# A change to a kernel

A Trainium2 kernel in Tile. Each change is traced through the code before it is run; then its result is given, and at the end why.

## The inputs

From the reference program:

~~~python
D_MODEL = 1024
BATCH = 1
SEQ = 512
DEPTH = 1
DN_HEADS = 4
DN_HEAD_DIM = 128
DN_WIDTH = DN_HEADS * DN_HEAD_DIM
CONV_WIDTH = 4
CHUNK = 64
SWA_HEADS = 8
SWA_KV_HEADS = 2
SWA_GROUP = SWA_HEADS // SWA_KV_HEADS
SWA_HEAD_DIM = 64
SWA_WIDTH = SWA_HEADS * SWA_HEAD_DIM
SWA_KV_WIDTH = SWA_KV_HEADS * SWA_HEAD_DIM
WINDOW = 128
MIX_WIDTH = DN_WIDTH + SWA_WIDTH
IN_SIZES = (3 * DN_WIDTH, DN_WIDTH, DN_HEADS, DN_HEADS, SWA_WIDTH, SWA_KV_WIDTH, SWA_KV_WIDTH)
IN_COLS = sum(IN_SIZES)
N_EXPERTS = 32
TOP_K = 4
D_FF = D_MODEL
SWIGLU_ALPHA = 1.702
SWIGLU_LIMIT = 7.0
MOE_BLOCK = 128
EPS = 1e-6
NEG = -1e30
kernel_name = 'hybrid_deltanet_swa_moe_adaln'
_drawn_inputs = setup_inputs
def setup_inputs(seed: int = 0) -> dict:
    key = jax.random.key(seed)
    ks = jax.random.split(key, 24)
    L = DEPTH
    def nrm(k, shape, scale):
        return jax.random.normal(k, shape, jnp.float32) * scale
    dt = jnp.exp(jax.random.uniform(ks[8], (L, DN_HEADS), jnp.float32,
                                    math.log(1e-3), math.log(1e-1)))
    return {
        'x': nrm(ks[0], (BATCH, SEQ, D_MODEL), 1.0),
        'c': nrm(ks[1], (BATCH, D_MODEL), 1.0),
        'w_ada': nrm(ks[2], (L, D_MODEL, 6 * D_MODEL), 0.5 * D_MODEL ** -0.5),
        'b_ada': nrm(ks[3], (L, 6 * D_MODEL), 0.02),
        'norm1_w': 1.0 + nrm(ks[4], (L, D_MODEL), 0.02),
        'w_in': nrm(ks[5], (L, D_MODEL, IN_COLS), D_MODEL ** -0.5),
        'conv_w': nrm(ks[6], (L, CONV_WIDTH, 3 * DN_WIDTH), CONV_WIDTH ** -0.5),
        'a_log': jnp.log(jax.random.uniform(ks[7], (L, DN_HEADS), jnp.float32, 1.0, 16.0)),
        'dt_bias': dt + jnp.log(-jnp.expm1(-dt)),
        'dn_norm_w': 1.0 + nrm(ks[9], (L, DN_HEAD_DIM), 0.02),
        'q_norm_w': 1.0 + nrm(ks[10], (L, SWA_HEAD_DIM), 0.02),
        'k_norm_w': 1.0 + nrm(ks[11], (L, SWA_HEAD_DIM), 0.02),
        'sinks': nrm(ks[12], (L, SWA_HEADS), 1.0),
        'w_out': nrm(ks[13], (L, MIX_WIDTH, D_MODEL), MIX_WIDTH ** -0.5),
        'norm2_w': 1.0 + nrm(ks[14], (L, D_MODEL), 0.02),
        'w_router': nrm(ks[15], (L, D_MODEL, N_EXPERTS), D_MODEL ** -0.5),
        'b_router': nrm(ks[16], (L, N_EXPERTS), 0.01),
        'w_up': nrm(ks[17], (L, N_EXPERTS, D_MODEL, 2 * D_FF), D_MODEL ** -0.5),
        'b_up': nrm(ks[18], (L, N_EXPERTS, 2 * D_FF), 0.01),
        'w_down': nrm(ks[19], (L, N_EXPERTS, D_FF, D_MODEL), D_FF ** -0.5),
        'b_down': nrm(ks[20], (L, N_EXPERTS, D_MODEL), 0.01),
    }
def setup_inputs(seed=0):
    import zlib
    import numpy as np
    out = dict(_drawn_inputs(seed))
    spreads = {}
    factors = {'norm1_w': 5.3,
     'dn_norm_w': 6.733,
     'q_norm_w': 8.0,
     'k_norm_w': 8.0,
     'sinks': 44.136,
     'norm2_w': 11.554,
     'b_router': 21.733,
     'b_up': 48.695,
     'b_down': 177.061}
    for name, (base, spread) in spreads.items():
        noise = np.random.default_rng([zlib.crc32(name.encode()), seed]).standard_normal(out[name].shape)
        drawn = base * np.exp(spread * noise) if base else spread * noise
        out[name] = jnp.asarray(drawn.astype(out[name].dtype))
    for name, factor in factors.items():
        out[name] = (out[name] * factor).astype(out[name].dtype)
    return out
~~~

## The kernel

This version passes the check below. Parts that the changes do not touch are left out, as marked.

~~~python
from collections import defaultdict
from contextlib import ExitStack, nullcontext
import numpy as np
import concourse.bass as bass
import concourse.tile as tile
from concourse import mybir
from concourse._compat import with_exitstack
F32 = mybir.dt.float32
F32R = mybir.dt.float32r
I32 = mybir.dt.int32
U32 = mybir.dt.uint32
AF = mybir.ActivationFunctionType
OP = mybir.AluOpType
# ... lines 14 to 16 left out
P = 128
D = 1024
T = 512
NT = T // P
KT = D // P
NE = 32
# ... lines 23 to 32 left out
SLACK = 0.1
CONV_END = "V"
PR = {"swa": 1, "conv": 5, "cend": 4, "in": 4, "late": 1, "z": 2, "load": 1, "yS": 7, "fin": 3, "rt": 4, "yT": 3, "rec": 1, "oout": 2}
# ... lines 36 to 40 left out
SW = 256
NSTAT = 1
NB = [4] + [7, 5, 5, 4, 4, 4] + [3] * 9 + [2] * 14 + [1] * 2
NBMAX = max(NB)
SEQ = [4, 2, 3, 2, 4, 2, 2, 2, 3, 3, 3, 2, 4, 5, 2, 4, 3, 2, 2, 3, 2, 7, 2, 3, 3, 2, 5, 2, 2, 3, 1, 1]
ORDER = []
for _n in SEQ:
    ORDER.append(next(_r for _r in range(NE) if NB[_r] == _n and _r not in ORDER))
def _bonus(e):
    return np.where(e < NSTAT, 100000 * (NSTAT - e), 0)
LASTING = ("ID", "I64", "IOTA", "JADD64", "CAPR", "PIDX")
def _constants():
# ... lines 53 to 70 left out
    parts += [
        ("LT", p[:, None] < p[None, :]),
        ("IOTA", np.broadcast_to(np.arange(SW)[None, :], (P, SW))),
        ("TOKT", p[:, None] + P * np.arange(NT)[None, :] - T),
# ... lines 75 to 77 left out
        ("ROWT", T + p[:, None]),
# ... lines 79 to 82 left out
        ("CAPR", np.broadcast_to((32 * np.asarray(NB))[None, :], (P, NE))),
# ... lines 84 to 97 left out
class Flow:
# ... lines 99 to 107 left out
    def add(self, prio, gen):
        t = [prio, len(self.tasks), self.now, None, gen]
        self.tasks.append(t)
        self.step(t)
# ... lines 112 to 118 left out
    def start(self, t):
        at = max(t[2], self.free[t[3][0][0]])
        for tag in t[3][2:]:
# ... lines 122 to 124 left out
            if n >= 0:
                at = max(at, sorted(self.back[tag])[n])
        return at
    def run(self):
        while True:
# ... lines 130 to 133 left out
            for t in self.tasks:
# ... lines 135 to 141 left out
                at = self.start(t)
                if at is not None:
                    can.append((at, t))
            else:
                first = min(at for at, _ in can)
                at, t = min((c for c in can if c[0] <= first + SLACK), key=lambda c: (c[1][0], c[0], c[1][1]))
# ... lines 148 to 150 left out
                self.free[eng] = at + cost
                self.now = at + cost + self.LAT[eng]
                t[2] = at if t[3][0] == "D&" else self.now
                self.step(t)
@with_exitstack
def layer_kernel(ctx: ExitStack, tc: tile.TileContext, A, out, probe=None):
    nc = tc.nc
    V, S, G, TE = nc.vector, nc.scalar, nc.gpsimd, nc.tensor
# ... lines 159 to 163 left out
    const = ctx.enter_context(tc.tile_pool(name="const", bufs=1))
# ... lines 165 to 170 left out
    ce = early.enter_context(tc.tile_pool(name="ce", bufs=1, reuse_waits="tile"))
# ... lines 172 to 193 left out
    cst = const.tile([P, NLAST], F32, name="cst")
    cse = ce.tile([P, CST.shape[1] - NLAST], F32, name="cse")
    def C(name, a=0, b=None):
        o, w = COFF[name]
        t, o = (cst, o) if o < NLAST else (cse, o - NLAST)
        return t[:, o + a:o + (w if b is None else b)]
    ident = C("ID")
# ... lines 201 to 207 left out
    for i in range(NT):
# ... lines 209 to 216 left out
    small = ce.tile([P, 48], F32, name="small")
# ... lines 218 to 221 left out
    eps_t = ce.tile([P, 4], F32, name="eps_t")
# ... lines 223 to 225 left out
    TAGS = {"cv": 4, "hu": 3, "act": 3, "aT": 4}
    one = const.tile([P, 1], F32, name="one")
# ... lines 228 to 232 left out
        V.tensor_scalar(in_, in_, scale, eps, op0=OP.mult, op1=OP.add)
        S.activation(out_, in_, AF.Ln)
        S.activation(out_, out_, AF.Exp, scale=-0.5)
        V.tensor_tensor(tmp, out_, out_, op=OP.mult)
        V.scalar_tensor_tensor(tmp, tmp, -0.5, in_, op0=OP.mult, op1=OP.mult)
        V.scalar_tensor_tensor(out_, tmp, 1.5, out_, op0=OP.add, op1=OP.mult)
    cols = ce.tile([P, 83], F32, name="cols")
# ... lines 240 to 244 left out
    state = {}
    def behind(late, early):
        tc.add_manual_dep(late.ins, early.ins.name,
                          mybir.DependencyInfo(mybir.DependencyClass.NoSync, mybir.DependencyReason.DATA), reason="order")
    def high(x_, hi):
        S.copy(hi.bitcast(F32R), x_)
    def low(x_, hi, lo, eng):
        eng.tensor_tensor(lo.bitcast(F32R), x_, hi, op=OP.subtract)
        return hi.bitcast(F32R), lo.bitcast(F32R)
    def split(x_, hi, lo, eng):
        high(x_, hi)
        return low(x_, hi, lo, eng)
# ... lines 257 to 259 left out
    cact = ce.tile([P, 8], F32, name="cact")
    def silu_c():
        S.activation(cact, cols[:, 0:8], AF.Exp, scale=-1.0)
        V.tensor_scalar(cact, cact, 1.0, None, op0=OP.add)
        V.reciprocal(cact, cact)
        V.tensor_tensor(cact, cact, cols[:, 0:8], op=OP.mult)
    rstd = ce.tile([P, 3, NT], F32, name="rstd")
    ss1 = ce.tile([P, 2, NT], F32, name="ss1")
    hT = [wk("h", "hT", 8) for _ in range(KT)]
    for i in range(NT):
# ... lines 270 to 286 left out
    sc1 = ce.tile([P, 2, 8], F32, name="sc1")
    a1 = ce.tile([P, 8], F32, name="a1")
    hht = [big("hh", "hhi", 2).rearrange("p (k t) -> p k t", t=T) for _ in range(2)]
# ... lines 290 to 297 left out
    zt = [big("z", "sw", 2) for _ in range(2)]
    swt = [t[:, :1536].rearrange("p (i n) -> p i n", n=768) for t in zt]
    av = ce.tile([P, NT, 8], F32, name="av")
    wth = [t[:, 776 * j:776 * j + 776] for t in (big("q", "wth", 1), big("oS", "wth", 1)) for j in range(2)]
    wth += [wk("kv", "wth", 2, D)[:, :776] for _ in range(2)] + [wk("x", "wth", 4, D)[:, :776] for _ in range(2)]
# ... lines 303 to 328 left out
    def win_half(t, lo, hf, eng):
        hs = slice(D * hf, D * hf + D)
        h, l = split(t[:, hs], wk("x", "wih", 4, D), lo[:, hs], eng)
# ... lines 332 to 340 left out
    with tc.manual_schedule(engines={nc.vector.engine, nc.scalar.engine, nc.tensor.engine}):
        for k in range(KT + 1):
# ... lines 343 to 364 left out
            if k:
                for i in range(NT):
                    tok_mm(i, k - 1)
                mm3(tg[0:8], [w[:, 0:8] for w in wtok[k - 1]], hx[k - 1], k == 1, k == KT)
    flow = Flow({"a": 2, "d": 3, "s": 2, "o": 1, "cv": 4, "sv": 2, "x": 4, "r": 3, "m": 7, "L0": 1, "L1": 1, "lp": 6, "room": 2, "kv": 2, "sm": 2,
                 "qS": 2, "on": 2})
# ... lines 371 to 376 left out
    gb = ce.tile([P, NT, 2, 4], F32, name="gb")
    ea = ce.tile([P, 4], F32, name="ea")
    xa = ce.tile([P, NT, 4], F32, name="xa")
    mn = ce.tile([P, NT, 4], F32, name="mn")
    be = ce.tile([P, NT, 4], F32, name="be")
    gP = ce.tile([P, 2, 2, 8], F32, name="gP")
    egc = ce.tile([P, 2, 8], F32, name="egc")
    ekd = ce.tile([P, 2, 8], F32, name="ekd")
    dec = ce.tile([P, 2, 2, 8], F32, name="dec")
    def gates():
# ... lines 387 to 391 left out
        for i in range(NT):
# ... lines 393 to 395 left out
        V.tensor_copy(av, tt[:, 0:8 * NT].rearrange("p (i n) -> p i n", n=8))
        flow.give("s")
        yield "V", 0.15
        V.tensor_tensor(xa, av[:, :, 0:4], bc(small[:, None, 4:8], [P, NT, 4]), op=OP.add)
# ... lines 400 to 407 left out
        V.scalar_tensor_tensor(xa, xa, 0.0, mn, op0=OP.max, op1=OP.add)
        V.scalar_tensor_tensor(gb[:, :, 0, :], xa, -1.0, bc(ea[:, None, :], [P, NT, 4]), op0=OP.mult, op1=OP.mult)
        V.tensor_scalar(be, be, 1.0, None, op0=OP.add)
# ... lines 411 to 427 left out
        TE.matmul(pg2[:, 0:16], lhsT=C("UINC"), rhs=gl, start=True, stop=True)
        TE.matmul(pg2[:, 16:32], lhsT=C("USTR"), rhs=gl, start=True, stop=True)
        for hp in range(2):
            TE.matmul(pg2[:, 32 + 16 * hp:48 + 16 * hp], lhsT=bc(C("HPM", hp, hp + 1), [P, P]), rhs=gl, start=True, stop=True)
# ... lines 432 to 447 left out
        V.scalar_tensor_tensor(e, a, 0.0, e, op0=OP.min, op1=OP.subtract)
        yield "S", ts(T)
        S.activation(e, e, AF.Exp)
    def win(c0):
# ... lines 452 to 454 left out
        lo, ws = None, []
        for hf in range(2):
# ... lines 457 to 462 left out
            if lo is None:
                lo = slot("wl")
            h, l = low(t[:, hs], h, lo[:, hs], (V, G)[hf])
# ... lines 466 to 526 left out
    g2s = const.tile([P, 256], F32, name="g2s")
# ... lines 528 to 565 left out
    kS = const.tile([P, T], F32, name="kS")
    ssq = ce.tile([P, NT, 10], F32, name="ssq")
    rq = ce.tile([P, NT, 10], F32, name="rq")
    rt = ce.tile([P, NT, 10], F32, name="rt")
# ... lines 570 to 572 left out
        V.tensor_scalar(in_, in_, scale, eps, op0=OP.mult, op1=OP.add)
# ... lines 574 to 577 left out
        V.tensor_tensor(tmp, out_, out_, op=OP.mult)
        V.scalar_tensor_tensor(tmp, tmp, -0.5, in_, op0=OP.mult, op1=OP.mult)
        V.scalar_tensor_tensor(out_, tmp, 1.5, out_, op0=OP.add, op1=OP.mult)
    def swa_norms():
        for i in range(NT):
# ... lines 583 to 621 left out
    def swa_weights(i, kv):
        yield [("heads", i), ("late", 5)]
        k0 = 0 if i else P
        w = 256 - k0
# ... lines 626 to 628 left out
        for jj in range(2):
            yield "P", 0.0034 * w, "s"
            pl = bank("s", "ps_l")
            for j in range(2):
                TE.matmul(pl[:, 256 * j + k0:256 * j + 256], lhsT=qS[i][o, 2 * jj + j, :],
                          rhs=kS[o, P * (i - 1) + k0:P * (i + 1)], start=True, stop=True)
            for j in range(2):
                h = 2 * jj + j
                yield "V", tv(w)
                V.scalar_tensor_tensor(L[:, h, k0:], C("RELM", k0, 256), -(2.0 ** -(4 * kv + h + 1)),
                                       pl[:, 256 * j + k0:256 * j + 256], op0=OP.mult, op1=OP.add)
# ... lines 640 to 645 left out
        V.tensor_reduce(mx, L[:, :, k0:], axis=AX.X, op=OP.max)
        V.tensor_tensor(mx, mx, small[:, 8:16][:, hs], op=OP.max)
        V.tensor_scalar(nm, mx, -1.0, None, op0=OP.mult)
        for h in range(4):
            yield "S", ts(w)
            S.activation(L[:, h, k0:], L[:, h, k0:], AF.Exp, bias=nm[:, h:h + 1], accum_out=den[:, h:h + 1])
# ... lines 652 to 656 left out
        V.tensor_tensor(den, den, es, op=OP.add)
        V.reciprocal(den, den)
        for q in range(2):
            hh = slice(2 * q, 2 * q + 2)
            yield "G", tg_(2 * w)
            G.tensor_tensor(L[:, hh, k0:], L[:, hh, k0:], bc(den[:, hh, None], [P, 2, w]), op=OP.mult)
# ... lines 663 to 702 left out
    U64, ST64, I64 = (bc(C(n)[:, None, :], [P, 8, 64]) for n in ("U64", "ST64", "I64"))
    LV = [bc(C(f"LV{i}")[:, None, :], [P, 8, 64]) for i in range(6)]
    Vt, Kg, Kd, aq, Am, XTs = {}, {}, {}, {}, {}, {}
    nrm = ce.tile([P, 6, 2, 8], F32, name="nrm")
# ... lines 707 to 738 left out
        V.tensor_scalar(rqp, rqp, EPS, float(P), op0=OP.add, op1=OP.mult)
        flow.give("d")
        flow.mark("rq", p)
    def decay(p):
# ... lines 743 to 750 left out
        TE.matmul(pD, lhsT=C("USTR"), rhs=flat(Gm), start=True, stop=True)
# ... lines 752 to 792 left out
    def turned(p):
# ... lines 794 to 852 left out
        V.tensor_tensor(XT, Am[p], LV[0], op=OP.mult)
        yield "V", tv(M)
        V.tensor_tensor(XT, XT, I64, op=OP.add)
# ... lines 856 to 926 left out
    bcv, wo, y1 = {}, [], [[None, None] for _ in range(NT)]
    g2p = const.tile([P, 512], F32, name="g2p")
    h2d = dram.tile([ROWS, D], F32, name="h2d")
    ted = dram.tile([2 * NE * CAP, 1], F32, name="ted")
    sums = const.tile([P, 2, NT, NE], F32, name="sums")
    gsa, ohs = sums[:, 0], sums[:, 1]
    oha = kS.rearrange("p (i k e) -> p i k e", k=TOPK, e=NE)
    slots = const.tile([P, NT, 3, TOPK], F32, name="slots")
    ten = const.tile([P, SW], F32, name="ten")
# ... lines 936 to 944 left out
    def loads():
# ... lines 946 to 955 left out
        for i in range(NT):
# ... lines 957 to 1016 left out
    def out_delta(i):
        yield [("wod",), ("yS", i), ("oT", 2 * i + 1)]
        for hf in range(2):
# ... lines 1020 to 1026 left out
            flow.add(PR["rt"] - 1, out_end(i, hf, a))
# ... lines 1028 to 1034 left out
        V.tensor_tensor(yv, yv, tmp, op=OP.add)
# ... lines 1036 to 1038 left out
    def table(i, s0, pay, sels):
# ... lines 1040 to 1043 left out
        for k2 in range(2):
            sel.append(sels[k2]().rearrange("p (k s) -> p k s", k=2))
            for k in (2 * k2, 2 * k2 + 1):
                if s0:
                    V.tensor_scalar(sel[k2][:, k % 2], C("IOTA"), float(s0), slots[:, i, 0, k:k + 1], op0=OP.add, op1=OP.is_equal)
                else:
                    V.tensor_scalar(sel[k2][:, k % 2], C("IOTA"), slots[:, i, 0, k:k + 1], None, op0=OP.is_equal)
# ... lines 1051 to 1055 left out
    def router_bias():
        yield [("wr",), ("s2",)]
        s2c = ce.tile([P, KT], F32, name="s2c")
        state["sb"] = sb = ce.tile([P, NE], F32, name="sb")
        yield "P", 0.9, "s"
        pb = bank("s", "ps_sb")
        for k in range(KT):
            TE.matmul(pb[:, k:k + 1], lhsT=bcv["s2"][:, P * k:P * k + P], rhs=ident[:, 0:1], start=True, stop=True)
        yield "V", 0.15
        V.tensor_copy(s2c, pb[:, 0:KT])
        flow.give("s")
        yield "P", 0.9, "s"
        pb = bank("s", "ps_sb")
        for k in range(KT):
            TE.matmul(pb[:, 0:NE], lhsT=bc(s2c[:, k:k + 1], [P, P]), rhs=state["wr"][:, k, :], start=(k == 0), stop=(k == KT - 1))
        yield "V", 0.15
        V.tensor_tensor(sb, pb[:, 0:NE], small[:, 16:48], op=OP.add)
        flow.give("s")
        flow.mark("bias")
    def second_norm(i, ssb, h2):
        for hf in range(2):
            yield [("y", i, hf)]
            yield "S", ts(T), "s"
            S.activation(bank("s", "junk"), y1[i][hf], AF.Square, accum_out=ssb[:, hf:hf + 1])
            flow.give("s")
        yield "V", 0.12
        V.tensor_tensor(ssb[:, 0:1], ssb[:, 0:1], ssb[:, 1:2], op=OP.add)
        yield from newton(ssb[:, 2:3], ssb[:, 0:1], EPS, 1.0 / D, ssb[:, 3:4])
        flow.mark("rstd", i)
        yield [("h2T", i)]
        for hf in range(2):
            hs = slice(512 * hf, 512 * hf + 512)
            yield "V", tv(T)
            V.scalar_tensor_tensor(h2[:, hs], h2[:, hs], ssb[:, 2:3], bcv["s2"][:, hs], op0=OP.mult, op1=OP.add)
        yield "S", 0.1
        S.dma_start(h2d[P * i:P * i + P], h2)
        flow.give("x")
        see(f"h2_{i}", h2)
        flow.mark("h2", i)
    spare = []
    def rooms():
        yield [("oT", 7)]
        if "room" not in state:
            state["room"] = True
            t = big("z", "room", 2)
            spare.extend([[t[:, 512 * q:512 * q + 512] for q in (0, 1)], [t[:, 512 * q:512 * q + 512] for q in (2, 3)]])
        yield "N", 0.0, "room"
        return spare.pop(0)
    def leave(room):
        spare.append(room)
        flow.give("room")
    def route(i):
        xm = y1[i]
        yield [("y", i, 0), ("wr",), ("a2",)] + [("route", i - 2)] * (i > 1)
        yield "N", 0.0, "cv"
# ... lines 1111 to 1120 stand in the diff
        flow.add(PR["rt"] - 0.2 * i, second_norm(i, ssb, h2))
        room = yield from rooms()
        h2T = []
        for hf in range(2):
            hs = slice(512 * hf, 512 * hf + 512)
            yield [("y", i, hf)]
            yield "V", tv(T)
            V.tensor_tensor(h2[:, hs], xm[hf], bcv["a2"][:, hs], op=OP.mult)
            yield "P", 0.45, "s"
            pt = bank("s", "ps_h2T")
            for k in range(4):
                TE.transpose(pt[:, P * k:P * k + P], h2[:, 512 * hf + P * k:512 * hf + P * k + P], ident)
            yield "S", ts(T)
            t = room[hf]
            S.copy(t, pt)
            flow.give("s")
            h2T.append(t)
        flow.mark("h2T", i)
        wr = state["wr"]
        tag = "od"[i % 2]
        yield "P", 1.0, tag
        pr = bank(tag, "ps_rt")
        lgT, pos, pte = pr[:, 2 * NE:2 * NE + P], pr[:, NE:2 * NE], pr[:, SW:2 * SW]
        lg = pr[:, 0:NE]
        for z in range(2):
            for q in range(4):
                k = 2 * q + z
                TE.matmul(lgT[NE * q:NE * q + NE], lhsT=wr[:, k, :], rhs=h2T[k // 4][:, P * (k % 4):P * (k % 4) + P],
                          start=(z == 0), stop=(z == 1))
        leave(room)
        yield "V", 0.25
        V.tensor_copy(lTs, lgT)
        yield "P", 0.2
        for q in range(2):
            TE.matmul(lg, lhsT=lTs, rhs=C("I64", NE * q, NE * q + NE), start=(q == 0), stop=(q == 1))
        ix = ce.tile([P, 8], U32, name="ix", bufs=2)
        si4 = ce.tile([P, TOPK], I32, name="si4", bufs=2)
        yield [("rstd", i), ("bias",)]
        yield "V", 1.0
        V.scalar_tensor_tensor(lo, lg, ssb[:, 2:3], state["sb"], op0=OP.mult, op1=OP.add)
        V.max(v8, lo)
        V.max_index(ix, v8, lo)
        V.tensor_copy(i4, ix[:, 0:4])
        V.tensor_tensor(oh, bc(C("IOTA")[:, None, 0:NE], k3), bc(i4[:, :, None], k3), op=OP.is_equal)
        V.tensor_reduce(ohs[:, i], oh.rearrange("p k e -> p e k"), axis=AX.X, op=OP.add)
        V.tensor_scalar(g4[:, 4:5], v8[:, 0:1], -1.0, None, op0=OP.mult)
        flow.mark("chosen", i)
        yield "P", 0.2
        for q in range(i):
# ... lines 1170 to 1175 stand in the diff
        V.tensor_tensor(t3, oh, bc(pos[:, None, :], k3), op=OP.mult)
        V.tensor_reduce(slots[:, i, 0], t3, axis=AX.X, op=OP.add)
        V.tensor_copy(si4, slots[:, i, 0])
        V.tensor_scalar(si4, si4, P - 1, None, op0=OP.bitwise_and)
        V.tensor_scalar(slots[:, i, 2], si4, -1.0, C("TOKT", i, i + 1), op0=OP.mult, op1=OP.add)
        room = yield from rooms()
        yield "V", 1.6
        pay, sum_ = table(i, 0, pay, [lambda: room[0], lambda: room[1]])
        sum_(pte)
        leave(room)
        yield "V", 0.5
        V.tensor_reduce(gsa[:, i], pay[:, :, 1].rearrange("p k e -> p e k"), axis=AX.X, op=OP.add)
        if i == 0:
            V.tensor_copy(ten, pte)
        else:
            V.tensor_tensor(ten, ten, pte, op=OP.add)
        flow.mark("ten", i)
        yield [("h2", i)]
        flow.give(tag, "cv")
        flow.mark("route", i)
    stores = []
    def finish(i):
        yield [("route", i), ("bd",), ("g2",)]
        xm = y1[i]
        see(f"gs{i}", gsa[:, i])
        yield "V", 0.3, "sv"
        fin = wk("sv", "fin", 2)
        gs = fin[:, 0:3 * NE].rearrange("p (c e) -> p c e", e=NE)
        V.tensor_copy(gs[:, 0:3:2].bitcast(F32R), bc(gsa[:, i, None], [P, 2, NE]))
        V.tensor_tensor(gs[:, 1].bitcast(F32R), gsa[:, i], gs[:, 0], op=OP.subtract)
        gT = fin[:3 * NE, P:2 * P].bitcast(F32R)
        yield "P", 0.12, "s"
        pg = bank("s", "ps_gT")
        TE.transpose(pg[:3 * NE, 0:P], fin[:, 0:3 * NE], ident)
        yield "S", 0.3
        S.copy(gT, pg[:3 * NE, 0:P])
        flow.give("s")
        for hf in range(2):
            yield "P", 0.25, "s"
            pb = bank("s", "ps_bd")
            TE.matmul(pb, lhsT=gT, rhs=state["bdr"][:, 512 * hf:512 * hf + 512], start=True, stop=True)
            yield "V", tv(T), "cv"
            tmp = wk("cv", "bt", 4)
            V.tensor_tensor(tmp, pb, bcv["g2"][:, 512 * hf:512 * hf + 512], op=OP.mult)
            flow.give("s")
            yv = xm[hf]
            yield ("G", tg_(T)) if i < NT - 1 else ("V", tv(T))
            (G if i < NT - 1 else V).tensor_tensor(yv, yv, tmp, op=OP.add)
            flow.give("cv")
            if i < NT - 1:
                yield "G", 1.0
            stores.append((G if i < NT - 1 else S).dma_start(out[P * i:P * i + P, 512 * hf:512 * hf + 512], yv))
        flow.give("sv")
    def recur():
# ... lines 1230 to 1234 left out
        for n in range(8):
# ... lines 1236 to 1253 left out
            flow.add(PR["oout"], output(n, vn, Sst))
            if n < 7:
                Snew = ml2.tile([P, 4, P], F32, name="Sst")
                yield "P", 0.45, "d", "d"
                pS = [bank("d", "ps_s") for _ in range(2)]
# ... lines 1259 to 1279 left out
        for p in range(2):
            for hp in range(2):
                o = slice(64 * hp, 64 * hp + 64)
                TE.matmul(pA[o, P * p:P * p + P], lhsT=aq[p][o, n, :], rhs=vn[o, p, :], start=True, stop=True)
        pB = pA[:, 2 * P:]
        if n:
            for p in range(2):
                for hp in range(2):
                    TE.matmul(pB[64 * hp:64 * hp + 64, P * p:P * p + P], lhsT=qT[:, p, n, hp, :], rhs=Sst[:, 2 * p + hp, :],
                              start=True, stop=True)
        flow.mark("ob", n)
        on = ml2.tile([P, 2, P], F32, name="on")
        yield "S", ts(256)
        S.copy(on, pA[:, 0:256].rearrange("p (q e) -> p q e", e=P))
        if n:
            for p in range(2):
                yield "V", tv(P)
                V.scalar_tensor_tensor(on[:, p], pB[:, P * p:P * p + P], egc[:, p, n:n + 1], on[:, p], op0=OP.mult, op1=OP.add)
        flow.give("s")
        ssd = ml2.tile([P, 2], F32, name="ssd")
        osq = ml2.tile([P, 2, P], F32, name="osq")
        for p in range(2):
            yield "S", ts(P)
            S.activation(osq[:, p], on[:, p], AF.Square, accum_out=ssd[:, p:p + 1])
        yield [("rq", 0), ("rq", 1)]
        yield "V", 0.25
        V.tensor_scalar(ssd, ssd, 1.0 / P, None, op0=OP.mult)
        V.scalar_tensor_tensor(ssd, nrm[:, 5, :, n], EPS, ssd, op0=OP.mult, op1=OP.add)
        yield "S", 0.45
        S.activation(ssd, ssd, AF.Ln)
        S.activation(ssd, ssd, AF.Exp, scale=-0.5)
        for p in range(2):
            yield "V", tv(P)
            V.tensor_scalar(on[:, p], on[:, p], ssd[:, p:p + 1], None, op0=OP.mult)
        yield "P", 0.25, "s"
        pt = bank("s", "ps_oT")
        for p in range(2):
            TE.transpose(pt[:, P * p:P * p + P], on[:, p], ident)
        flow.give("on")
        yield [("z", h) for h in range(4)]
        yield "V", tv(256)
        V.tensor_tensor(state["oT"][:, :, ch], pt[:, 0:256].rearrange("p (h c) -> p h c", c=64), state["zT"][:, :, ch], op=OP.mult)
        flow.give("s")
        flow.mark("oT", n)
    ex = ce.tile([P, 3, NE], F32, name="ex")
    kr, perm = (ex[:, q] for q in (0, 1))
    cnt = const.tile([P, NE], F32, name="cnt")
    ec = const.tile([P, 8], F32, name="ec")
    eri = const.tile([NE, NE], I32, name="eri")
# ... lines 1329 to 1334 stand in the diff
    permc = ex[:, 1:3].rearrange("p c e -> p (c e)")
    def ranks():
        yield [("chosen", 2), ("oT", 7)]
        yield "N", 0.0, "d", "d"
        pa, pb = bank("d", "ps_cnt"), bank("d", "ps_cnt")
        for i in range(NT):
            yield [("chosen", i)]
            yield "P", 0.2
            TE.matmul(pa[:, 0:NE], lhsT=bc(one, [P, P]), rhs=ohs[:, i], start=(i == 0), stop=(i == NT - 1))
            for j in range(P // NE):
                TE.matmul(pb[NE * j:NE * j + NE, 0:1], lhsT=ohs[:, i], rhs=one, start=(i == 0), stop=(i == NT - 1))
        yield "V", 0.4
        V.scalar_tensor_tensor(kr, pa[:, 0:NE], float(NE), C("KROW"), op0=OP.mult, op1=OP.add)
        V.tensor_copy(ec[:, 1:2], pb[:, 0:1])
        V.scalar_tensor_tensor(ec[:, 0:1], ec[:, 1:2], float(NE), C("KCOL"), op0=OP.mult, op1=OP.add)
        flow.give("d", "d")
        yield "V", 0.6
        V.tensor_scalar(kr, kr, ec[:, 0:1], None, op0=OP.is_gt)
        V.tensor_reduce(ec[:, 2:3], kr, axis=AX.X, op=OP.add)
        for c in range(2):
            V.tensor_scalar(ex[:, 1 + c], C("IOTA", 0, NE), ec[:, 2:3], C("ISC", c, c + 1), op0=OP.is_equal, op1=OP.mult)
        flow.mark("perm")
        yield "P", 0.3, "d"
        pe = bank("d", "ps_er")
        TE.matmul(pe[:NE, 0:NE], lhsT=bc(C("PIDX")[:NE], [NE, NE]), rhs=perm[:NE], start=True, stop=True)
        TE.matmul(pe[:NE, NE:2 * NE], lhsT=bc(ec[:NE, 1:2], [NE, NE]), rhs=perm[:NE], start=True, stop=True)
        yield "S", 0.5
        S.copy(eri, pe[:NE, 0:NE])
        S.copy(cnti, pe[:NE, NE:2 * NE])
        S.copy(cnt[:NE], pe[:NE, NE:2 * NE])
        flow.give("d")
    def places():
        yield [("perm",)] + [("ten", i) for i in range(NT)]
        yield "P", 0.5, "d"
        pgi = bank("d", "ps_gi")
        for g in range(ngr):
            TE.matmul(pgi[:, NE * g:NE * g + NE], lhsT=ten[:, P * g:P * g + P], rhs=perm, start=True, stop=True)
        yield "V", 0.2
        V.tensor_scalar(gi.rearrange("p g e -> p (g e)"), pgi[:, :NE * ngr], C("ROWT"), None, op0=OP.add)
        flow.give("d")
        for w, n in pieces:
            yield "P", 0.9, "d"
            pv = bank("d", "ps_sl")[:, :2 * n * NE].rearrange("p (b c e) -> p b c e", c=2, e=NE)
            for b in range(n):
                for j in range(P // w):
                    TE.matmul(pv[w * j:w * j + w, b].rearrange("p c e -> p (c e)"), lhsT=ten[:, 64 * b:64 * b + w], rhs=permc,
                              start=True, stop=True)
            yield "S", 0.2
            S.copy(sg[w], pv[:, :, 1])
            yield "V", 0.6
            for b in range(n):
                V.tensor_scalar(si[w][:, b], pv[:, b, 0], float(P // w), C("JROW%d" % w, b % 2, b % 2 + 1), op0=OP.mult, op1=OP.add)
            flow.give("d")
    first.close()
    ml = early.enter_context(tc.tile_pool(name="ml", bufs=2, reuse_waits="tile"))
    once = ExitStack()
    lp = once.enter_context(tc.tile_pool(name="lp", reuse_waits="tile", bufs=1))
    n2q = lp.tile([P, 256], F32, name="n2q")
    G.dma_start(n2q, _ap(A["norm2_w"], 0, [[256, 4], [0, 32], [1, 256]]))
    state["LL"] = big("l1", "LL", 1)
    with tc.manual_schedule(engines={nc.vector.engine, nc.scalar.engine, nc.tensor.engine, nc.gpsimd.engine, nc.sync.engine}):
        columns(rows2, 32, 51)
        for i in range(NT):
            (V.tensor_copy if i % 2 else S.copy)(swt[i // 2][:, i % 2, 0:512], tq[i])
        for i in range(2):
            (V.tensor_copy if i % 2 else S.copy)(swt[i][:, :, 512:768], tkv[i].rearrange("p (i n) -> p i n", n=256))
        def chain(*tasks):
            for t in tasks:
                yield from t
        def swa():
            flow.add(PR["swa"], swa_norms())
            for i in range(NT):
                flow.add(PR["swa"], swa_heads(i))
                for kv in range(2):
                    flow.add(PR["swa"], swa_weights(i, kv))
                    flow.add(PR["swa"] - 1, swa_values(i, kv))
            yield [("norms",)]
        order = [(n, p, c0 + 256 * p) for p in range(2) for n, c0 in (("k", 512), ("q", 0), ("v", 1024))]
        flow.add(1, gates())
        wins[512, 0] = wins[512, 1] = w0s
        for hf in range(2):
            flow.mark("win", 512, hf)
        flow.taken.update({"x": 2, "r": 1})
        flow.free["V"] = 1.9
        flow.add(0, chain(*(win(c0) for c0 in [c for _, _, c in order][1:] + [1536, 1536 + 256])))
        flow.add(PR["conv"], chain(*(conv(p, n, c0, PR["cend"]) for n, p, c0 in order)))
        for p in range(2):
            for f in (lengths, decay, turned, inverse, levels):
                flow.add(PR["in"] + (f is levels), f(p))
        flow.add(PR["swa"], swa())
        flow.add(1, late_loads())
        flow.add(PR["late"], chain(*(late(r) for r in range(2, 6))))
        flow.add(PR["z"], chain(*(gate(p, PR["z"]) for p in range(2))))
        flow.add(PR["load"], loads())
        flow.add(PR["rec"], recur())
        for i in range(NT):
# ... lines 1431 to 1438 stand in the diff
        flow.run()
    early.close()
    ringe = ctx.enter_context(tc.tile_pool(name="ringe", bufs=RINGE, reuse_waits="tile"))
    ring2 = ctx.enter_context(tc.tile_pool(name="ring2", bufs=RING2, reuse_waits="tile"))
    w_up, b_up, w_down = A["w_up"], A["b_up"], A["w_down"]
    state.update(chunk=0)
    def units(n):
        return [(64 * q, 64) for q in range(n // 2)] + [(32 * (n - 1), 32)] * (n % 2)
    def widths(n):
        return sorted({w for _, w in units(n)}, reverse=True)
    AHEAD = [(ring2, "x")] + [(ring, "r")] * RING
    LATE = [(None, "v")] * RING3 + [(ringe, "e")] * RINGE
    TURN = [(ring2, "w")] * 4
    def wslot():
        n = state["chunk"]
        state["chunk"] += 1
        rings = TURN + TURN + AHEAD + LATE + TURN if n < 20 else TURN + LATE + TURN + AHEAD
        pool, tag = rings[n if n < 20 else (n - 20) % 16]
        return pool.tile([P, SLOT], F32, name="we", tag=tag, bufs=RINGS[tag])
    def load_bias(e, n, b):
        bu = b_up[0, e:e + 1] if isinstance(e, int) else b_up[0, bass.ds(e, 1)]
        for w in widths(n):
            bv = bu.rearrange("o (h j n) -> (o j) h n", h=2, j=P // w)
            bt = b[w].rearrange("(j q r) (h n) -> j q r h n", q=w // 32, r=32, h=2)
            for q in range(w // 32):
                nc.sync.dma_start(bt[:, q, 0], bv)
    def weights_of(e):
        if isinstance(e, int):
            return w_up[0, e], w_down[0, e]
        return tuple(w[0, bass.ds(e, 1)].rearrange("o r n -> (o r) n") for w in (w_up, w_down))
    def load_up(up, then=None, at=0):
        wu = []
        for k in range(KT):
            if k == at and then is not None:
                then()
            t = wslot()
            nc.sync.dma_start(t, up[P * k:P * k + P])
            wu.append(t.rearrange("p (h n) -> p h n", h=2))
        return wu
    def load_down(dn):
        wd = []
        for kt in range(0, KT, 2):
            t = wslot().rearrange("p (f n) -> p f n", n=D)
            nc.sync.dma_start(t, dn[P * kt:P * kt + 256].rearrange("(p f) n -> p f n", f=2))
            wd += [t[:, 0], t[:, 1]]
        return wd
# ... lines 1485 to 1492 stand in the diff
    def room_for(name, bufs=1):
        return ctx.enter_context(tc.tile_pool(name=name, bufs=bufs, side="right", reuse_waits="tile"))
    ringo, hup, actp, moe, aTp, ringy, moel, misc = (room_for(n) for n in ("ringo", "hu", "act", "moe", "aT", "ringy", "moel", "misc"))
    LATE[:RING3] = [(ringo, "v")] * (RING3 - 1) + [(ringy, "vy")]
    bias = [{w: misc.tile([P, 16 * w], F32, name=f"bias{w}{q}") for w in (32, 64)} for q in range(2)]
    for b in bias:
        for t in b.values():
            G.memset(t, 0.0)
    pU = ctx.enter_context(tc.tile_pool(name="pU", bufs=UBANKS, space=PSUM, reuse_waits="tile"))
    pT_ = ctx.enter_context(tc.tile_pool(name="pT", bufs=2, space=PSUM, reuse_waits="tile"))
    def gather(n, gidx):
        xs = []
        for g in range((n + 3) // 4):
            rows_ = 32 * min(4, n - 4 * g)
            xg = moe.tile([P, D], F32, name="xg", bufs=3)
            xs.append((xg, rows_))
            G.memset(xg[:rows_], 0.0)
            state["gather"] = G.indirect_dma_start(
                out=xg[:rows_], out_offset=None, in_=h2d, in_offset=bass.IndirectOffsetOnAxis(ap=gidx(g)[:rows_], axis=0),
                bounds_check=T - 1, oob_is_err=False)
        return xs
    def turn(xs):
        xT = []
        for xg, rows_ in xs:
            xt_ = moe.tile([P, KT, P], F32, name="xTe", bufs=3)
            for hf in range(2):
                pt = pT_.tile([P, 512], F32, name="ps_xTe", tag="t").rearrange("p (k t) -> p k t", t=P)
                for k in range(4):
                    TE.transpose(pt[:, k, :rows_], xg[:rows_, 512 * hf + P * k:512 * hf + P * k + P], ident[:rows_, :rows_])
                state["turned", hf] = (S.copy if hf else V.tensor_copy)(xt_[:, 4 * hf:4 * hf + 4, :rows_], pt[:, :, :rows_])
            xT.append(xt_)
        return xT
    def spread_bias(n, b):
        bbs = {}
        for w in widths(n):
            bbs[w] = misc.tile([P, 2, 8 * w], F32, name=f"bb{w}", bufs=1)
            V.stream_shuffle(bbs[w].rearrange("p h n -> p (h n)"), b[w], [0] * 32)
        return bbs
    def passes(n):
        out_, banks = [[]], 0
        for u in units(n):
            if banks + u[1] // 32 > UBANKS - 1:
                out_.append([])
                banks = 0
            out_[-1].append(u)
            banks += u[1] // 32
        return out_
    def turns(us, z):
        return us if z % 2 == 0 else us[::-1]
# ... lines 1542 to 1544 left out
    def up_pass(us, wu, xT, at, last=None):
        pu = {u: [pU.tile([P, 512], F32, name="ps_up", tag="u") for _ in range(u[1] // 32)] for u in us}
        for z, ks in enumerate(STEPS):
            for f in at.pop(ks[0], ()):
# ... lines 1549 to 1560 left out
    def swiglu(u, pu, bbs):
# ... lines 1562 to 1564 left out
        g, sgm = (hup.tile([P, 512], F32, name="hu", bufs=TAGS["hu"])[:, 0:m] for _ in range(2))
        l = actp.tile([P, 512], F32, name="act", bufs=TAGS["act"])[:, 0:m]
        V.tensor_tensor(g, pg, bbs[w][:, 0], op=OP.add)
        V.tensor_scalar(g, g, 7.0, None, op0=OP.min)
# ... lines 1569 to 1571 left out
        V.tensor_tensor(g, g, sgm, op=OP.mult)
        V.scalar_tensor_tensor(l, l, 1.0, g, op0=OP.add, op1=OP.mult)
# ... lines 1574 to 1584 left out
        py = {u: pU.tile([P, 512], F32, name="ps_dn", tag="u") for u in us}
# ... lines 1586 to 1601 left out
    lstd = dram.tile([NE, 3], I32, name="lstd")
    ntot = const.tile([1, 1], I32, name="ntot")
    tedv = ted.rearrange("(e s) c -> e (s c)", s=CAP)
    def overflow_list():
        te2 = sums.rearrange("p c i e -> p (c i e)")
        for i in range(NT):
            pay = hup.tile([P, 512], F32, name="pay", tag="hu", bufs=TAGS["hu"])
            _, sum_ = table(i, SW, pay[:, 0:256], [lambda: hup.tile([P, 512], F32, name="sel", tag="hu", bufs=TAGS["hu"])] * 2)
# ... lines 1610 to 1618 left out
        for q, t in enumerate((ten, te2)):
            TE.matmul(pt[:64, SW * q:SW * q + SW], lhsT=C("I64"), rhs=t[:, 0:SW], start=True, stop=True)
        te3 = aTp.tile([P, 512], F32, name="te3", tag="aT", bufs=TAGS["aT"])
        io = bc(C("IOTA")[:NE, None, 0:P], [NE, 4, P])
# ... lines 1623 to 1627 left out
        V.tensor_scalar(te4[:NE, 0:P], C("IOTA")[:NE, 0:P], float(T), None, op0=OP.add)
        V.memset(te4[NE:64, 0:P], 0.0)
        G.dma_start(tedv[:, T:CAP], te4[:64, 0:P])
        yield
        ta = hup.tile([P, 512], F32, name="ov", tag="hu", bufs=TAGS["hu"])
        tv = ta[:NE].rearrange("p (q e) -> p q e", e=NE)
        ov, nov, cumi, oh_, cm, tri, er = (tv[:, q] for q in range(8, 15))
        w = ec[:NE]
        V.tensor_tensor(ov, cnt[:NE], C("CAPR")[:NE], op=OP.subtract)
        V.memset(nov, 0.0)
        for m in range((T - 32 + OVER - 1) // OVER):
            V.scalar_tensor_tensor(nov, ov, float(OVER * m), nov, op0=OP.is_gt, op1=OP.add)
        yield
        pn = pT_.tile([P, 512], F32, name="ps_nov", tag="t")
        TE.transpose(pn[:NE, 0:NE], nov, ident[:NE, :NE])
        V.tensor_copy(cm, pn[:NE, 0:NE])
        V.tensor_scalar(tri, C("IOTA")[:NE, 0:NE], C("PIDX")[:NE], None, op0=OP.is_ge)
        yield
        TE.matmul(pn[:NE, NE:2 * NE], lhsT=cm, rhs=tri, start=True, stop=True)
        V.tensor_copy(cumi, pn[:NE, NE:2 * NE])
        V.tensor_scalar(oh_, cumi, C("PIDX")[:NE], None, op0=OP.is_le)
        V.tensor_reduce(w[:, 3:4], oh_, axis=AX.X, op=OP.add)
        V.tensor_tensor(oh_, oh_, cumi, op=OP.mult)
        V.tensor_reduce(w[:, 4:5], oh_, axis=AX.X, op=OP.max)
        V.tensor_tensor(w[:, 4:5], C("PIDX")[:NE], w[:, 4:5], op=OP.subtract)
        V.tensor_scalar(oh_, C("IOTA")[:NE, 0:NE], w[:, 3:4], None, op0=OP.is_equal)
        V.tensor_copy(er, eri)
        V.tensor_tensor(nov, oh_, er, op=OP.mult)
        V.tensor_reduce(w[:, 5:6], nov, axis=AX.X, op=OP.add)
        V.tensor_tensor(nov, oh_, C("CAPR")[:NE], op=OP.mult)
        V.tensor_reduce(w[:, 6:7], nov, axis=AX.X, op=OP.add)
        V.scalar_tensor_tensor(w[:, 6:7], w[:, 4:5], float(OVER), w[:, 6:7], op0=OP.mult, op1=OP.add)
        V.scalar_tensor_tensor(w[:, 6:7], w[:, 5:6], float(CAP), w[:, 6:7], op0=OP.mult, op1=OP.add)
        V.tensor_scalar(w[:, 7:8], w[:, 6:7], float(NE * CAP), None, op0=OP.add)
        lst = const.tile([NE, 3], I32, name="lst")
        V.tensor_copy(lst, w[:, 5:8])
        V.tensor_copy(ntot, cumi[0:1, NE - 1:NE])
        G.dma_start(lstd, lst)
    down_of = {0: ahead[1]}
    second = const.tile([1, 1], I32, name="second")
    def fetch_up(q):
        r = ORDER[q]
        e = nc.sync.value_load(second if q == 1 else eri[0:1, r:r + 1], min_val=0, max_val=NE - 1)
        def then():
            for p in range(q) if q == 1 else ():
                load_bias(ORDER[p], NB[ORDER[p]], bias[p % 2])
            load_bias(e, NB[r], bias[q % 2])
        ws = weights_of(e)
        wu = load_up(ws[0], then, THEN if q > 1 else THEN1)
        if q > 1:
            down_of[q - 1] = load_down(state["dn"])
        state["dn"] = ws[1]
# ... lines 1680 to 1686 stand in the diff
        behind(G.tensor_copy(second, eri[0:1, ORDER[1]:ORDER[1] + 1]), state["gather"])
        ups = {0: ahead[0], 1: fetch_up(1)}
        xs[1] = rows_of(1)
        xT = {0: turn(xs.pop(0))}
        for d in stores[-2:]:
            behind(d, state["turned", 1])
        bbs = {0: spread_bias(NB[ORDER[0]], bias[0])}
        acts, pend, last = {}, [], {}
        for q in range(NE + 1):
            if q < NE:
                r = ORDER[q]
                last[q] = None
                if len(units(NB[r])) > 1:
                    last[q] = units(NB[r])[-1], TE.value_load(cnti[0:1, r:r + 1], min_val=0, max_val=T)
                def turn_acts():
                    for p, u, l in pend:
                        acts.setdefault(p, {})[u] = turn_act(u, l)
                    pend.clear()
                def turn_next():
                    if q + 1 < NE:
                        xT[q + 1] = turn(xs.pop(q + 1))
                    if q + 2 < NE:
                        xs[q + 2] = rows_of(q + 2)
                if 1 < q + 1 < NE:
                    ups[q + 1] = fetch_up(q + 1)
                elif q + 1 == NE:
                    down_of[q] = load_down(state["dn"])
                for z, us in enumerate(passes(NB[r])):
                    pu = up_pass(us, ups[q], xT[q], {3: [turn_acts], 5: [turn_next] if z == 0 else []}, last[q])
                    for u in us:
                        pend.append((q, u, swiglu(u, pu[u], bbs[q])))
                xT.pop(q), ups.pop(q), bbs.pop(q)
            else:
                turn_acts()
            if q >= OVQ:
                next(overflow, None)
            if q:
                r = ORDER[q - 1]
                us = units(NB[r])
                py = down(us, down_of.pop(q - 1), acts.pop(q - 1), last.pop(q - 1))
                for u in us:
                    put(u, py[u], si[u[1]][:, u[0] // 64, r:r + 1], sg[u[1]][:, u[0] // 64, r:r + 1])
            if q >= OVQ:
                next(overflow, None)
            if q + 1 < NE:
                bbs[q + 1] = spread_bias(NB[ORDER[q + 1]], bias[(q + 1) % 2])
    total = nc.values_load(ntot, min_val=0, max_val=NE - 1)
    with tc.For_i(0, total, 1) as it:
        l1 = misc.tile([1, 3], I32, name="l1", bufs=1)
        nc.sync.dma_start(l1, lstd[bass.ds(it, 1)])
        e = nc.sync.value_load(l1[0:1, 0:1], min_val=0, max_val=NE - 1)
        rows2 = [nc.sync.value_load(l1[0:1, 1 + q:2 + q], min_val=q * NE * CAP, max_val=(q + 1) * NE * CAP - OVER) for q in range(2)]
        tk, tg = (ted[bass.ds(v, OVER)] for v in rows2)
        ts = misc.tile([P, 1], F32, name="ts", bufs=1)
        nc.sync.dma_start(ts[:OVER], tk)
        gx = misc.tile([P, 1], I32, name="gx", bufs=1)
        V.tensor_copy(gx[:OVER], ts[:OVER])
        sl = misc.tile([P, 2, 2], F32, name="sl", bufs=1)
# ... lines 1745 to 1747 left out
        sx = misc.tile([P, 2], I32, name="sx", bufs=1)
        V.tensor_scalar(sx, sl[:, 0], 2.0, C("JADD64"), op0=OP.mult, op1=OP.add)
# ... lines 1750 to 1752 left out
        bo, xo, us = spread_bias(OVER // 32, bias[0]), turn(gather(OVER // 32, lambda g: gx)), units(OVER // 32)
        pu = up_pass(us, wu, xo, {})
        py = down(us, wd, {u: turn_act(u, swiglu(u, pu[u], bo)) for u in us})
# ... lines 1756 to 1772 left out
~~~

## The check

Each version is built for the chip and then run in the instruction-level simulator with its race detector on. The run must end, and the outputs must be finite and agree with the reference within bounds. A version can fail by a data race, a semaphore race, a deadlock, NaN or inf, wrong values, a read of memory that it has not written, or a refusal by the build. The simulator fills memory that was never written with NaN and refuses most reads of bytes that still belong to an earlier tile. Tile gives a tile its slot at its first write; tiles of one tag take their slots in the order in which the code first writes them, while other ready work may be reordered; a deadlock over slots is found when the kernel is built. The race detector takes semaphore waits and drains, with what follows from them, as order. Queue order serves between TensorE's matmuls and transposes, except in the row-tile case below; on another engine it does not order a compute instruction's write after an earlier compute instruction's read, whatever the distance. It also counts as data races, when nothing orders them, two engines on one PSUM bank and 32-partition quadrant, reads included; two matmuls from different row tiles of one tiling mode into one bank and quadrant; and two Pool instructions in which different Q7 cores both read or both write the same 16 partitions, the cores being counted from each operand's start partition. A wait on an engine's compute instruction covers its earlier compute instructions. Most reads of SBUF or PSUM bytes last written under another tensor's name are refused, padding included.

## Change 1, to the kernel above

~~~diff
--- before.py
+++ after.py
@@ -1111,10 +1111,10 @@
         rt = wk("cv", "rt", 4)
         pay, t3, lTs = rt[:, 0:256], rt[:, 0:P].rearrange("p (k e) -> p k e", e=NE), rt[:, P:2 * P]
         cuts = {"at": 256}
-        for n, w in (("lo", NE), ("v8", 8), ("g4", 8), ("ss", 4), ("i4", 4)):
+        for n, w in (("lo", NE), ("v8", 8), ("g4", 8), ("ss", 4), ("i4", 4), ("k0", 2)):
             a = cuts["at"]
             cuts[n], cuts["at"] = rt[:, a:a + w], a + w
-        lo, v8, g4, ssb, i4 = (cuts[n] for n in ("lo", "v8", "g4", "ss", "i4"))
+        lo, v8, g4, ssb, i4, k0 = (cuts[n] for n in ("lo", "v8", "g4", "ss", "i4", "k0"))
         oh = oha[:, i]
         yield "N", 0.0, "x"
         h2 = wk("x", "h2", 4, D)
@@ -1170,6 +1170,21 @@
             TE.matmul(pos, lhsT=bc(one, [P, P]), rhs=ohs[:, q], start=(q == 0), stop=False)
         TE.matmul(pos, lhsT=C("LT"), rhs=ohs[:, i], start=(i == 0), stop=True)
         S.activation(g4[:, 0:4], v8[:, 0:4], AF.Exp, bias=g4[:, 4:5], accum_out=g4[:, 5:6])
+        yield "V", 0.4
+        V.tensor_copy(k0[:, 0:1], pos[:, 0:1])
+        V.tensor_scalar(k0[:, 1:2], pos[:, 0:1], -1.0, C("TOKT", i, i + 1), op0=OP.mult, op1=OP.add)
+        sel0 = lTs
+        V.tensor_scalar(sel0, C("IOTA", 0, P), k0[:, 0:1], ohs[:, i, 0:1], op0=OP.is_equal, op1=OP.mult)
+        yield "P", 0.15
+        at = pr[:, 2 * NE + P:2 * NE + P + 1]
+        TE.matmul(at, lhsT=sel0, rhs=k0[:, 1:2], start=True, stop=True)
+        yield "V", 0.1
+        if i == NT - 1:
+            V.scalar_tensor_tensor(gi0, at, C("ROWT"), at0, op0=OP.add, op1=OP.add)
+        elif i:
+            V.tensor_tensor(at0, at, at0, op=OP.add)
+        else:
+            V.tensor_copy(at0, at)
         yield "V", 1.0
         V.reciprocal(g4[:, 5:6], g4[:, 5:6])
         V.tensor_scalar(slots[:, i, 1], g4[:, 0:4], g4[:, 5:6], None, op0=OP.mult)
@@ -1329,6 +1344,8 @@
     cnti = const.tile([NE, NE], I32, name="cnti")
     ngr = (32 * NBMAX + P - 1) // P
     gi = const.tile([P, ngr, NE], I32, name="gi")
+    gi0 = const.tile([P, 1], I32, name="gi0")
+    at0 = ce.tile([P, 1], F32, name="at0")
     pieces = ((64, NBMAX // 2), (32, (NBMAX + 1) // 2))
     si = {w: const.tile([P, n, NE], I32, name=f"si{w}") for w, n in pieces}
     sg = {w: const.tile([P, n, NE], F32, name=f"sg{w}") for w, n in pieces}
@@ -1431,8 +1448,7 @@
             flow.add(PR["yS"], out_swa(i))
             flow.add(PR["yT"], out_delta(i))
             flow.add(PR["rt"] - 0.2 * i, route(i))
-            if i < NT - 1:
-                flow.add(PR["fin"], finish(i))
+            flow.add(PR["fin"], finish(i))
         flow.add(PR["rt"], router_bias())
         flow.add(PR["rt"] - 0.1, ranks())
         flow.add(0, places())
@@ -1485,8 +1501,6 @@
     ahead = weights_of(ORDER[0])
     ahead = (load_up(ahead[0]), load_down(ahead[1]))
     see("oT", state["oT"].rearrange("p h t -> p (h t)"))
-    for _ in finish(NT - 1):
-        pass
     mix.close()
     outv = {32: out.rearrange("r (j d) -> (r j) d", j=4), 64: out.rearrange("r (j d) -> (r j) d", j=2)}
     gate2 = {32: g2s, 64: g2p}
@@ -1680,7 +1694,7 @@
         return wu
     def rows_of(q):
         r = ORDER[q]
-        return gather(NB[r], lambda g: gi[:, g, r:r + 1])
+        return gather(NB[r], lambda g: gi[:, g, r:r + 1] if q else gi0)
     overflow = overflow_list()
     with tc.manual_schedule(engines={nc.sync.engine, nc.tensor.engine, nc.vector.engine, nc.scalar.engine}):
         xs = {0: rows_of(0)}
~~~

### Trace

1. The hunks, in order.
- `cuts`: adds `k0`, two columns of `rt` (tag `cv`).
- `route`: adds VectorE writes of `k0` and `sel0 = lTs`, one matmul into `at` in bank `pr`, and VectorE reads of `at` into `at0` or `gi0`.
- Declarations: `gi0` [128,1] I32 in `const`, `at0` [128,1] F32 in `ce`.
- Flow: `finish(3)` joins the flow.
- The late `finish(NT - 1)` loop goes.
- `rows_of(0)` takes its indices from `gi0`.

2. Does `k0` fit, and what does `sel0` overwrite? From 256: `lo` 256:288, `v8` 288:296, `g4` 296:304, `ss` 304:308, `i4` 308:312, `k0` 312:314. Other `wk("cv", ...)` tiles such as `bt` take a 512-wide product, so 314 fits. `lTs` is `rt[:, 128:256]`. It was last read by the `lg` matmuls. The new VectorE write follows the VectorE read of `lg`, which waits on those matmuls. `table` writes `pay = rt[:, 0:256]` later, over `sel0`. The VectorE read of `at` waits on the matmul that read `sel0` and precedes `table` in `route`; Tile tracks the write-after-read on `rt` besides. Both `k0` columns are written under `rt` before they are read.

3. Does `at` disturb the bank? Columns of `pr`: `lg` 0:32, `pos` 32:64, `lgT` 64:192, `at` 192:193, `pte` 256:512. The `at` matmul has `start=True`. The Trainium skill, "PSUM — Partial Sum Buffer", states that such a matmul clears the written-bits of the whole bank on the quadrants it writes, and leaves the data. The `pos` group ended with `stop=True` on the `LT` matmul before it, so no group is open. The later line `V.tensor_tensor(t3, oh, bc(pos[:, None, :], k3), op=OP.mult)` only reads `pos`. The matmuls of `sum_(pte)` are left out. TensorE against VectorE on this bank: the `at` matmul waits for `sel0`, a VectorE instruction later than both new reads of `pos`, and a wait covers earlier instructions. The next VectorE access reads `at` and so waits for the matmul. ScalarE's new neighbour, the `Exp`, touches only `rt`.

4. Are the new operands legal? Each VectorE instruction has at most one PSUM tensor input: `pos[:, 0:1]` or `at`. In `V.tensor_scalar(sel0, C("IOTA", 0, P), k0[:, 0:1], ohs[:, i, 0:1], ...)` both pointer scalars are fp32 [128,1] in SBUF. The matmul is K=128, M=128, N=1 in fp32, written to PSUM from partition 0. `gi0` is an I32 output in SBUF from an fp32 sum below 2^24, exact.

5. What lands in `at`? `pos[p, 0]` is the number of earlier tokens that chose expert 0. `sel0[p, s]` is 1 where token p chose expert 0 and `pos[p,0] == s`, for s in 0..127. `k0[p,1] = TOKT - pos = (p + 128 i - 512) - pos`. So `at[s] = token - 512 - s` if slot s was filled in tile i, else 0. With `ROWT = 512 + s`, `gi0[s]` is the token for a filled slot. An empty slot gives 512 + s, above `bounds_check=T - 1`, so the row is skipped and stays at the memset zero. This matches `gi`, since `slots[:, i, 2]` subtracts `pos & 127`.

6. Is `at0` ordered? Of the other routes' marks, `route(i)` waits only on `("route", i - 2)`, so routes 2 and 3 could overlap. But `route(i)` reads `ohs[:, q]` for q < i right after `yield "P", 0.2`, and priorities 4, 3.8, 3.6, 3.4 favour the later tile when two tasks can start together. Take route 2 at its `yield "V", 0.1` and route 3 close behind. Route 3 would have to pass its own `"V", 1.0`, `"P", 0.2`, `"V", 0.4`, `"P", 0.15` steps first. The order depends on `Flow` timings that are partly left out. If route 3 passed route 2, `gi0` would miss tile 2's tokens. The routes are paced by `("y", i, hf)` tile after tile, and `rooms()` and tags space them, so overtaking is possible but not shown. Route 1 before route 0 would read unwritten `at0`; the same pacing argues against it.

7. Is expert 0 the right expert for q = 0? `SEQ[0] = 4` and `NB[0] = 4`, so `ORDER[0] = 0`. `weights_of(ORDER[0])` loads expert 0 statically. `NSTAT = 1` gives expert 0 a bonus of 100000 in `_bonus`; counts contribute at most 512 × 32 = 16384, so expert 0 ranks first, given that `KROW` and `KCOL` (left out) carry the bonus. The passing code pairs `gi[:, g, 0:1]` with those static weights, which needs exactly that. `gather(4, ...)` runs g = 0 only, with `rows_ = 128`, so `gi0[:128]` covers it. `gi0` lives in `const` and outlasts `early.close()`; `at0` is last read inside the flow.

8. Can `finish(3)` run inside the flow? It waits on `("route", 3), ("bd",), ("g2",)`; all are marks that `finish(0..2)` or `route` already meet. It takes `sv`, `s` and `cv` and gives each back: `s` three times, `cv` twice, `sv` once. `route(3)` gives `cv` before its mark. The yields for i = 3 are `("V", tv(T))` as a tuple of the usual shape; no yield precedes `S.dma_start`, which is only emitted after the add. It reads `gsa[:, 3]`, written in `route(3)`. `overflow_list` overwrites `sums` later in program order. The tiles it uses (`y1`, `bcv`, `bdr`) were alive later before, so they are alive now.

9. What went with the removed block? `stores[-2:]` held the two ScalarE stores of tile 3, placed `behind` `state["turned", 1]`, a ScalarE copy traced after them. Now the last two appended depend on the flow. `finish(3)` starts after `("route", 3)`. `finish(2)` starts after `("route", 2)` with priority 3, better than 3.4. It likely ends first, leaving `stores[-2:]` as before. If a GpSimd store of tile 2 were among them, it would only gain an order edge after a copy that hangs on the GpSimd gather; whether that closes a cycle depends on the Pool order, which the first `manual_schedule` fixes only among flow instructions.

10. Does the edge now close a cycle? The stores of tile 3 are now traced inside the first `manual_schedule`, which includes `nc.scalar.engine`. The edge puts them after the ScalarE copy in `turn`, traced in the second `manual_schedule`. If flow ScalarE instructions are traced after the stores and chained behind them, and the turned copy needs those, the order is circular. Candidates: `S.copy(sg[w], ...)` in `places`, priority 0, ready at `("ten", 3)`, before `("route", 3)`; two pieces, so they come well ahead of the two `hf` trips of `finish(3)`. The stores are then the last ScalarE instructions of the flow. The copy needs the gather (`gi0`, `h2d`, slots of `moe`), and `moe` opens after `mix.close()`, on the right side. If its bytes overlap `y1[3]`, its first write waits for release of `y1[3]`, which needs the stores. That lifetime was the same before, with the stores reading `yv` from a pool closed ahead of `moe`, and the layout is unchanged apart from 4 bytes. The printed lines show no instruction between the stores and the copy that must both follow the first and precede the second.

11. Weighing. No fault is certain on the printed lines. Possible ones, in order of meeting: a build-time cycle from `behind` against the manual order (step 10), then an overtaking route on `at0` (step 6). The riskiest new access is the `at` matmul into the bank holding `pos`; `stop=True` on the `LT` matmul and the wait for `sel0` close it. The version is expected to pass, with a deadlock as the main risk.

Verdict before the run: it passes the check (chance of passing: 62 in 100).

### Result

The version deadlocked.

~~~text
DeadlockException: Deadlock detected!
  line 1783, in kernel: with tile.TileContext(nc) as tc:
~~~

## Trying a fix

The message names only the TileContext exit at line 1783, so no instruction or tile. The change moved `finish(3)` from between the two `manual_schedule` blocks into the first, which fixes the order of ScalarE and Pool by trace. The last two entries of `stores` now carry that order, yet `behind(d, state["turned", 1])` still puts them after a ScalarE copy traced in the second block. Step 10 raised this edge and left it open. Likely the fixed order puts the copy after the stores, through instructions chained behind them: a circle. If tile 2's Pool stores are last, the same edge binds them. A repair can leave each store free to issue in its flow position. Dropping the edge does so for either engine; moving `finish(3)` back would undo the change.

~~~diff
--- before.py
+++ after.py
@@ -1703,6 +1703,4 @@
         xs[1] = rows_of(1)
         xT = {0: turn(xs.pop(0))}
-        for d in stores[-2:]:
-            behind(d, state["turned", 1])
         bbs = {0: spread_bias(NB[ORDER[0]], bias[0])}
         acts, pend, last = {}, [], {}
~~~

Without the edge no printed dependency makes a flow store wait for a later-traced instruction. The edge was a NoSync ordering request, and the data waits of the stores on `yv` remain with Tile, as for tiles 0 and 1. Remaining risks are an order fault that the deadlock hid, such as a route overtaking another on `at0`, and slot waits in left-out lines. The tile-by-tile pacing makes a pass likely. Chance of passing: 85 in 100.

The patched version passed the check.

The patched version passed, not run on a chip. Removing the edge cures the fault for the check; the request to place two stores late is given up. The run does not show whether two instructions or a longer chain closed the circle. The try says "the two `manual_schedule` blocks" and "the first": three are printed, and `finish(3)` moved from between the last two into the second. Moving it back would undo only one part of the change.

## Why change 1 failed

In the passing kernel `finish(NT - 1)` ran after `flow.run()`, between the flow's `tc.manual_schedule` block and the one after it. Its two `S.dma_start` stores therefore had no fixed place on ScalarE and could be ordered behind the later copy. In change 1 they are traced in the flow's block, which fixes their place, and the edge still asks that they follow a copy traced in the next block. What carries the fixed order on to the copy is not shown, and which two stores are the last in `stores` rests partly on left-out lines of `Flow`; the runs show only that the circle needs the edge.

The rule is that an order edge must not oppose an order already fixed. It comes from the code and the runs. A longer route to the circle is possible (not run): the store, then a later `S.copy(sg[w], pv[:, :, 1])`, then waits or slot releases on other engines, then the copy.

The edge is `NoSync` and guards no bytes, and the circle needs it, so its removal cures the fault.

On a chip. The build stops while the instructions are being ordered, so no program exists and nothing reaches a chip.

The trace in hindsight. Step 10 named the right edge and let it go: "the printed lines show no instruction between the stores and the copy that must both follow the first and precede the second". Such an instruction can be a later one of the flow's block, such as `S.copy(sg[w], ...)`, whose place after the stores step 10 ruled out. The code showed the lost protection: the removed `finish(NT - 1)` loop stood outside the manual blocks, and the blocks before and after it both list `nc.scalar.engine`. Steps 9 and 10 also miscount the blocks: an earlier `manual_schedule` is printed, over `for k in range(KT + 1):`, so the flow's block is the second of three.

"They come well ahead of the two `hf` trips" was also unchecked. The costs yielded in `places` ahead of the second `sg` copy, its own step included, add to 3.5. Those in `finish(3)` ahead of the first store, counted the same way, add to 0.97 plus two `tv(T)`, so the order was open. "Apart from 4 bytes" missed that two tiles were added, `gi0` and `at0`.

Step 11 ranked this risk first yet forecast a pass. The code that step 6 examined for overtaking on `at0` stands unchanged in the patched version, and no such fault showed in that run.

To carry over. When a change moves instructions into a `manual_schedule` block, list every manual edge such as `behind` that names them. Check whether an edge puts them after an instruction that must itself follow them, whether by manual order on the same engine or through waits and slot releases on other engines.
